# A change to a kernel

A Trainium2 kernel in Tile. Each change is traced through the code before it is run; then its result is given, and at the end why.

## The inputs

From the reference program:

~~~python
D_MODEL = 1024
BATCH = 1
SEQ = 256
DEPTH = 1
HEAD_DIM = 64
FOX_HEADS = 8
NSA_HEADS = 8
NSA_KV_HEADS = 2
CMP_BLOCK = 32
CMP_STRIDE = 16
CMP_HIDDEN = 256
SLC_BLOCK = 64
SLC_TOPK = 16
WINDOW = 512
Q_BLOCK = 128
N_GROUPS = 4
EXPERTS_PER_GROUP = 4
N_EXPERTS = N_GROUPS * EXPERTS_PER_GROUP
TOP_K_IN_GROUP = 2
D_EXPERT = 512
RMS_EPS = 1e-6
NEG_INF = -1e30
FORCE_SCORE = 1e4
FOX_W = FOX_HEADS * HEAD_DIM
NSA_W = NSA_HEADS * HEAD_DIM
NSA_KV_W = NSA_KV_HEADS * HEAD_DIM
IN_COLS = (FOX_W, FOX_W, FOX_W, FOX_HEADS,
           NSA_W, NSA_KV_W, NSA_KV_W, NSA_KV_W, NSA_KV_W, NSA_KV_W, NSA_KV_W, 3 * NSA_HEADS,
           D_MODEL, D_MODEL)
D_IN = sum(IN_COLS)
kernel_name = "hybrid_fox_nsa_hiermoe_block"
_drawn_inputs = setup_inputs
def setup_inputs(seed: int = 0) -> dict:
    key = jax.random.key(seed)
    ks = jax.random.split(key, 26)
    L = DEPTH
    def nrm(k, shape, scale):
        return jax.random.normal(k, shape, jnp.float32) * scale
    def gain(k, shape):
        return 1.0 + 0.02 * jax.random.normal(k, shape, jnp.float32)
    cmp_in = CMP_BLOCK * HEAD_DIM
    return {
        "x": nrm(ks[0], (BATCH, SEQ, D_MODEL), 1.0),
        "norm_mix_g": gain(ks[1], (L, D_MODEL)),
        "w_in": nrm(ks[2], (L, D_MODEL, D_IN), D_MODEL ** -0.5),
        "b_forget": jnp.linspace(1.0, 6.0, FOX_HEADS, dtype=jnp.float32)[None, :] + nrm(ks[3], (L, FOX_HEADS), 0.1),
        "fox_q_g": gain(ks[4], (L, HEAD_DIM)),
        "fox_k_g": gain(ks[5], (L, HEAD_DIM)),
        "nsa_q_g": gain(ks[6], (L, HEAD_DIM)),
        "nsa_k_g": gain(ks[7], (L, HEAD_DIM)),
        "cmp_k_w1": nrm(ks[8], (L, cmp_in, CMP_HIDDEN), cmp_in ** -0.5),
        "cmp_k_w2": nrm(ks[9], (L, CMP_HIDDEN, HEAD_DIM), CMP_HIDDEN ** -0.5),
        "cmp_k_pos": nrm(ks[10], (L, CMP_BLOCK, HEAD_DIM), 0.1),
        "cmp_v_w1": nrm(ks[11], (L, cmp_in, CMP_HIDDEN), cmp_in ** -0.5),
        "cmp_v_w2": nrm(ks[12], (L, CMP_HIDDEN, HEAD_DIM), CMP_HIDDEN ** -0.5),
        "cmp_v_pos": nrm(ks[13], (L, CMP_BLOCK, HEAD_DIM), 0.1),
        "w_fox_up": nrm(ks[14], (L, FOX_W, D_MODEL), FOX_W ** -0.5),
        "w_nsa_up": nrm(ks[15], (L, NSA_W, D_MODEL), NSA_W ** -0.5),
        "w_out": nrm(ks[16], (L, D_MODEL, D_MODEL), D_MODEL ** -0.5),
        "norm_ffn_g": gain(ks[17], (L, D_MODEL)),
        "w_group": nrm(ks[18], (L, D_MODEL, N_GROUPS), D_MODEL ** -0.5),
        "b_group": nrm(ks[19], (L, N_GROUPS), 0.01),
        "w_router": nrm(ks[20], (L, D_MODEL, N_EXPERTS), D_MODEL ** -0.5),
        "b_router": nrm(ks[21], (L, N_EXPERTS), 0.01),
        "w_gate": nrm(ks[22], (L, N_EXPERTS, D_MODEL, D_EXPERT), D_MODEL ** -0.5),
        "w_up": nrm(ks[23], (L, N_EXPERTS, D_MODEL, D_EXPERT), D_MODEL ** -0.5),
        "w_down": nrm(ks[24], (L, N_EXPERTS, D_EXPERT, D_MODEL), D_EXPERT ** -0.5),
    }
def setup_inputs(seed=0):
    import zlib
    import numpy as np
    out = dict(_drawn_inputs(seed))
    spreads = {}
    factors = {'norm_mix_g': 5.052,
     'fox_q_g': 8.0,
     'fox_k_g': 8.0,
     'nsa_q_g': 8.0,
     'nsa_k_g': 8.0,
     'cmp_k_pos': 5.161,
     'b_group': 46.36,
     'b_router': 55.927,
     'cmp_v_pos': 8.0,
     'norm_ffn_g': 8.0}
    for name, (base, spread) in spreads.items():
        noise = np.random.default_rng([zlib.crc32(name.encode()), seed]).standard_normal(out[name].shape)
        drawn = base * np.exp(spread * noise) if base else spread * noise
        out[name] = __import__('jax').numpy.asarray(drawn.astype(out[name].dtype))
    for name, factor in factors.items():
        out[name] = (out[name] * factor).astype(out[name].dtype)
    return out
~~~

## The kernel

This version passes the check below. Parts that the changes do not touch are left out, as marked.

~~~python
from contextlib import ExitStack
import concourse.bass as bass
import concourse.tile as tile
from concourse import mybir
from concourse.masks import make_identity
from concourse._compat import with_exitstack
F32 = mybir.dt.float32
F32R = mybir.dt.float32r
BF16 = mybir.dt.bfloat16
I32 = mybir.dt.int32
AF = mybir.ActivationFunctionType
ALU = mybir.AluOpType
# ... lines 13 to 16 left out
S = 256
D = 1024
# ... lines 19 to 23 left out
C_FQ, C_FK, C_FV, C_FF, C_NQ, C_KC, C_KW, C_GA, C_GB = 0, 512, 1024, 1536, 1544, 2056, 2568, 2848, 3872
@with_exitstack
def block_kernel(ctx, tc, a, out, dbg=None):
    nc = tc.nc
    V, A, G, T = nc.vector, nc.scalar, nc.gpsimd, nc.tensor
    stages = [ctx.enter_context(ExitStack()) for _ in range(7)]
    keep = ctx.enter_context(tc.tile_pool(name="keep", bufs=1))
    ps = ctx.enter_context(tc.tile_pool(name="ps", bufs=1, space=PSUM))
    names = {"o": ["o0"], "tp": ["tp0", "tp1"], "s": ["s0", "s1"], "z": ["z0", "z1", "z2"]}
    mws = [ctx.enter_context(tc.tile_pool(name="mw0", bufs=1, side="right"))]
# ... lines 34 to 37 left out
    act0 = stages[6].enter_context(tc.tile_pool(name="act0", bufs=1, reuse_waits="tile"))
    late = stages[2].enter_context(tc.tile_pool(name="late", bufs=1, reuse_waits="tile"))
    at = stages[1].enter_context(tc.tile_pool(name="at", bufs=1, reuse_waits="tile"))
    wk = stages[1].enter_context(tc.tile_pool(name="wk", bufs=2, reuse_waits="tile"))
    def bank(shape, kind, dt=F32):
        tag = names[kind].pop(0)
        names[kind].append(tag)
        return ps.tile(shape, dt, name=tag, tag=tag)
    def bcast(ap, n):
        return bass.AP(tensor=ap.tensor, offset=ap.offset, ap=[[0, 128], [1, n]])
    x_all = keep.tile([128, 2, D], F32, name="x", tag="x")
    x_sb = [x_all[:, t] for t in range(2)]
    gmr = at.tile([16, 128], F32, name="gmr")
    ident = keep.tile([128, 128], F32, name="ident")
    dist = at.tile([128, 256], F32, name="dist")
    w_in = a["w_in"][0].rearrange("(k p) n -> p k n", p=128)
# ... lines 54 to 60 left out
    def add_slots(pool, n):
        for _ in range(n):
            slots_.append((pool, f"m{len(slots_)}"))
    def load_expert(i):
        pr, m, c, e = i // 12, i // 4 % 3, i // 2 % 2, i % 2
        j, fine = i - sum(l < i for l in LATE), False
        if i in LATE:
            w = (wk, rt, lw)[LATE.index(i)].tile([128, 4, 512], F32, name="wl", tag=("gh", "yy", "wl")[LATE.index(i)])
        else:
# ... lines 70 to 72 left out
            if j < FINE:
                first.append(w)
        src = a[("w_gate", "w_up", "w_down")[m]][0, 2 * pr + e].rearrange("(k p) n -> p k n", p=128)
        src = src[:, c * 4:c * 4 + 4] if m < 2 else src[:, :, c * 512:c * 512 + 512]
        if i >= 90:
            rest.append((w, src))
            parts = () if e == 0 else ((0, 2), (2, 4)) if i < 95 else ((0, 2), (2, 3), (3, 4))
            for k0, k1 in parts:
                for w_, src_ in rest:
                    nc.sync.dma_start(out=w_[:, k0:k1], in_=src_[:, k0:k1])
            if e == 1:
                rest.clear()
        else:
            for k0, k1 in ((0, 2), (2, 4)) if fine else ((0, 4),):
                nc.sync.dma_start(out=w[:, k0:k1], in_=src[:, k0:k1])
        tiles.setdefault((2 * pr + e, m), {})[c] = w
    def rsqrt(y, v, n, nm):
        u = at.tile([128, 32], F32, name="rs_u", bufs=2)
        P = v.shape[0]
        V.tensor_scalar(y.bitcast(I32), v.bitcast(I32), -0.5, float(0x5f3759df), op0=ALU.mult, op1=ALU.add)
        for _ in range(3):
            V.scalar_tensor_tensor(u[:P, :n], y, -0.5, y, op0=ALU.mult, op1=ALU.mult)
            V.tensor_tensor(u[:P, :n], u[:P, :n], v, op=ALU.mult)
            V.scalar_tensor_tensor(y, u[:P, :n], 1.5, y, op0=ALU.add, op1=ALU.mult)
    def rms_ops(r):
# ... lines 98 to 100 left out
        return [lambda: V.tensor_scalar(y.bitcast(I32), v.bitcast(I32), -0.5, float(0x5f3759df), op0=ALU.mult, op1=ALU.add),
                lambda: (nw[0](), V.tensor_scalar(v4, v, 0.25, None, op0=ALU.mult)), ny,
                lambda: (nw[1](), V.tensor_scalar(v16, v, 0.0625, None, op0=ALU.mult)), ny, nw[2], ny]
    def split(Ht, Lt, src, eng=None):
        A.activation(Ht, src, AF.Copy)
        (eng or V).tensor_tensor(Lt, src, Ht.bitcast(F32), op=ALU.subtract)
# ... lines 107 to 114 left out
    line = []
    done_ = {"load": 0, "hi": 0, "lo": 0, "half": 0}
    def next_of(what):
        i = done_[what]
        done_[what] += 1
        return line[i] if i < len(line) else None
    def load(n=1):
        for _ in range(n):
            P = next_of("load")
            if P:
                P["raw"] = raw_of()
                nc.sync.dma_start(out=P["raw"], in_=P["ap"])
    def hi():
        P = next_of("hi")
        if P:
            P["H"] = piece_of("wH")
            A.activation(P["H"], P["raw"], AF.Copy)
    def lo(eng=None):
        P = next_of("lo")
        if P:
            P["L"] = piece_of("wL")
            (eng or V).tensor_tensor(P["L"], P["raw"], P["H"].bitcast(F32), op=ALU.subtract)
    def go():
        i = done_["half"]
        done_["half"] += 1
# ... lines 140 to 146 stand in the diff
                if k0 == 0:
# ... lines 148 to 176 stand in the diff
    hH = [pool.tile([128, 4, S], F32R, name="hH", tag="hH") for pool in (act0, act)]
    hL = [pool.tile([128, 4, S], F32R, name="hL", tag="hL") for pool in (act0, act)]
    st = at.tile([128, 2, 5], F32, name="st")
    rstd = at.tile([128, 2], F32, name="rstd")
    nrstd = at.tile([128, 2], F32, name="nrstd")
    spare = [mws[0].tile([128, 2, D], F32, name=f"m{i}", tag=f"m{i}") for i in range(5)]
    cdup = spare[0][:, 1].rearrange("p (t a e d) -> p t a e d", t=2, a=4, e=2)
    kraw = at.tile([128, 2, 2, 2, 64], F32, name="kraw")
    kss = at.tile([128, 2, 2, 2], F32, name="kss")
    v_s = at.tile([128, 2, 128], F32, name="v_s")
    v_w = at.tile([128, 2, 128], F32, name="v_w")
    warmer = keep.tile([128, 256], BF16, name="warmer")
    cold = bank([128, 512], "z")
    with tc.manual_schedule():
        nc.sync.dma_start(out=x_sb[0], in_=a["x"][0, 0:128, :])
# ... lines 192 to 194 left out
        for k in range(0, 8, 2):
            r = raw_of()
            Ht = piece_of("wH")
            nc.sync.dma_start(out=r, in_=w_in[:, k:k + 2, C_KC:C_KC + 512])
            if k == 0:
                nc.sync.dma_start(out=x_sb[1], in_=a["x"][0, 128:256, :])
            WA.append((Ht, r))
        rawB = []
        for i in range(2):
            r = spare[2 + i].rearrange("p a n -> p (a n)")[:, 0:1152].rearrange("p (k n) -> p k n", k=4)
            for c0, c1, c in ((C_KW, C_KW + 280, 0), (C_FF, C_FF + 8, 280)):
                nc.sync.dma_start(out=r[:, :, c:c + c1 - c0], in_=w_in[:, 4 * i:4 * i + 4, c0:c1])
            rawB.append(r)
        make_identity(nc, ident)
# ... lines 209 to 239 left out
        def heat(n):
            for i in range(n):
                T.matmul(cold[:, 0:256], warmer[:, 0:128], warmer, start=True, stop=True, skip_group_check=True)
        heat(16)
        p = bank([128, 512], "o")
        T.transpose(p[:, :16], gmr, ident[:16, :16])
        A.activation(gT, p[:, :16], AF.Copy)
        hp = {}
        def flip(k):
            hp[k] = bank([128, 256], ("tp", "s")[k % 2])
            for t in range(2):
                T.transpose(hp[k][:, t * 128:t * 128 + 128], x_sb[t][:, k * 128:(k + 1) * 128], ident)
        pA = [bank([128, 512], "z") for t in range(2)]
        def norm(src, k, ts):
            A.activation(hH[k // 4][:, k % 4, ts], src, AF.Copy, scale=g_mix[:, k:k + 1])
            V.scalar_tensor_tensor(hL[k // 4][:, k % 4, ts], src, g_mix[:, k:k + 1], hH[k // 4][:, k % 4, ts].bitcast(F32), op0=ALU.mult, op1=ALU.subtract)
        def mmA(k, t):
            (Ht, _), Lt = WA[k // 2], LA[k // 2]
            ts = slice(t * 128, t * 128 + 128)
            T.matmul(pA[t], hH[k // 4][:, k % 4, ts], Ht[:, k % 2], start=(k == 0), stop=False)
            T.matmul(pA[t], hH[k // 4][:, k % 4, ts], Lt[:, k % 2], start=False, stop=False)
            T.matmul(pA[t], hL[k // 4][:, k % 4, ts], Ht[:, k % 2], start=False, stop=(k == 7))
        LA = [piece_of("wL")]
        tl = [slice(t * 128, t * 128 + 128) for t in range(2)]
        def flip1(t):
            h = [bank([128, 128], ("tp", "s")[k]) for k in range(2)]
            for k in range(2):
                T.transpose(h[k], x_sb[t][:, k * 128:(k + 1) * 128], ident)
# ... lines 268 to 270 left out
        for k in range(2):
            norm(h1[k], k, tl[0])
            split(WA[0][0][:, k], LA[0][:, k], WA[0][1][:, k])
        mmA(0, 0)
        A.activation(spare[0][:, 0], x_sb[0], AF.Square, accum_out=st[:, 0, 0:1])
# ... lines 276 to 288 left out
        for k in range(2, 8, 2):
            for kk in (k, k + 1):
                norm(hp[kk], kk, slice(0, 256))
# ... lines 292 to 294 left out
            LA.append(piece_of("wL"))
            for kk in range(2):
                split(Ht[:, kk], LA[k // 2][:, kk], r[:, kk])
                if k == 6:
                    steps(2 + 9 * kk)
            if k == 2:
                A.activation(spare[0][:, 0], x_sb[1], AF.Square, accum_out=st[:, 1, 0:1])
            if k == 4:
                rms = [lambda: [V.tensor_scalar(st[:, t, 0:1], st[:, t, 0:1], 1.0 / D, EPS, op0=ALU.mult, op1=ALU.add) for t in range(2)]]
                rms += [lambda f=f: [g() for g in f] for f in zip(*(rms_ops(st[:, t]) for t in range(2)))]
                rms += [lambda: V.tensor_scalar(rstd, st[:, :, 1], -0.125, None, op0=ALU.mult),
# ... lines 306 to 313 left out
        for t in range(2):
            p, rs1 = pA[t], rstd[:, t:t + 1]
            A.activation(cdup[:, t], p[:, 0:256].rearrange("p (a d) -> p a d", a=4)[:, :, None, :].to_broadcast([128, 4, 2, 64]), AF.Copy, scale=rs1)
            A.activation(kraw[:, 0, t], p[:, 256:384].rearrange("p (g d) -> p g d", g=2), AF.Copy, scale=rs1)
            A.activation(v_s[:, t], p[:, 384:512], AF.Copy, scale=rs1)
    identb = keep.tile([128, 128], BF16, name="identb")
    V.tensor_copy(identb, ident)
    cmask = at.tile([128, 256], F32, name="cmask")
    V.tensor_scalar(cmask, dist, 0.0, BIG, op0=ALU.is_lt, op1=ALU.mult)
    tri = at.tile([128, 128], F32, name="tri")
    V.tensor_scalar(tri, dist[:, 128:256], 0.0, None, op0=ALU.is_le)
    ones = at.tile([128, 128], F32, name="ones")
    V.memset(ones, 1.0)
    alibi = at.tile([128, 8, 256], BF16, name="alibi")
    far = wk.tile([128, 256], F32, name="far", tag="ob")
    G.tensor_tensor(far, dist, cmask, op=ALU.add)
# ... lines 330 to 332 left out
    V.tensor_scalar(mcmp, dcmp, 0.0, BIG, op0=ALU.is_lt, op1=ALU.mult)
# ... lines 334 to 339 left out
    V.tensor_scalar(selt, selv, 2.5, None, op0=ALU.is_lt)
# ... lines 341 to 343 left out
    for i in range(4):
        r = slice(32 * i, 32 * i + 32)
        V.tensor_tensor(sel[r, i % 2], selv[r], selt[r], op=ALU.mult)
    hmt = at.tile([128, 8], F32, name="hmt")
    V.tensor_scalar(hmt, hm, 15.5, None, op0=ALU.is_lt)
    V.tensor_scalar(hm, hm, -0.5, None, op0=ALU.is_gt)
    V.tensor_tensor(hm, hm, hmt, op=ALU.mult)
    if FULL < CAP:
        V.memset(slot[:, FULL:], -1.0)
    before = keep.tile([128, 128], BF16, name="before")
    V.tensor_scalar(before, pmc, 0.0, None, op0=ALU.is_gt)
    V.scalar_tensor_tensor(before, identb, -1000.0, before, op0=ALU.mult, op1=ALU.add)
    oneb = warmer[:, 0:128]
    half = keep.tile([128, 2, 3], F32, name="half")
    V.memset(half, 0.0)
    V.memset(half[0:64, 0], 1.0)
    V.memset(half[64:128, 1], 1.0)
    smT = at.tile([128, 36], F32, name="smT")
    p = bank([128, 512], "tp")
    T.transpose(p[:, :36], small, ident[:36, :36])
    V.tensor_copy(smT, p[:, :36])
    gk_fox, gk_nsa = smT[:, 33:34], smT[:, 35:36]
    gq = at.tile([128, 2], F32, name="gq")
# ... lines 367 to 379 stand in the diff
    nqT = at.tile([128, 4, S], F32, name="nqT")
# ... lines 381 to 387 stand in the diff
    order = [i for i in range(96) if i not in LATE]
    bg = []
    bg2 = []
    def spot(n=1):
        for _ in range(n):
            if bg or bg2:
                (bg or bg2).pop(0)()
    def qk_heads(qT, gain):
        st_ = {}
        def squares(t):
            st_["sq"] = wk.tile([128, 8, 64], F32, name="sqq", bufs=1)
            A.activation(st_["sq"], st_["raw"][t], AF.Square)
        def sums(t):
            V.tensor_reduce(st_["ss"][:, t], st_["sq"], axis=AX.X, op=ALU.add)
        def roots():
            ssf = st_["ss"].rearrange("p t h -> p (t h)")
            V.tensor_scalar(ssf, ssf, 1.0 / 64, EPS, op0=ALU.mult, op1=ALU.add)
            st_["rs"] = wk.tile([128, 2, 8], F32, name="qrs")
            rsqrt(st_["rs"].rearrange("p t h -> p (t h)"), ssf, 16, "q")
        def scaled(t):
            V.tensor_tensor(st_["raw"][t], st_["raw"][t], st_["rs"][:, t, :, None].to_broadcast([128, 8, 64]), op=ALU.mult)
        def turned(t):
            p = bank([128, 4, 128], "tp")
            for j in range(4):
                T.transpose(p[:, j], st_["raw"][t][:, 2 * j:2 * j + 2].rearrange("p a d -> p (a d)"), ident)
            A.activation(qT[:, :, t * 128:t * 128 + 128], p, AF.Copy, scale=gain)
        def done(t, p):
            if t == 0:
                st_["raw"] = [wk.tile([128, 8, 64], F32, name="qraw", bufs=2) for _ in range(2)]
                st_["ss"] = wk.tile([128, 16], F32, name="qss").rearrange("p (t h) -> p t h", t=2)
            A.activation(st_["raw"][t], p.rearrange("p (h d) -> p h d", h=8), AF.Copy, scale=rstd[:, t:t + 1])
            if t == 0:
                bg.append(lambda: squares(0))
            else:
                bg.extend([lambda: (sums(0), squares(1)), nothing, lambda: (sums(1), roots()), lambda: (scaled(0), scaled(1)), nothing,
                           lambda: turned(0), lambda: turned(1)])
        return done
# ... lines 425 to 449 stand in the diff
            for t, c in ((0, slice(0, 128)), (1, slice(128, 384))):
                for i in (1, 0):
                    r = slice(64 * i, 64 * i + 64)
                    T.matmul(ps_[i][:, c], nqT[r, pr, t * 128:t * 128 + 128], kSW[r, b, g, 0:128 * (t + 1)], start=True, stop=True)
        return dict(scores=scores, more=[[alibi[:, 2 * pr + i, 128:256], alibi[:, 2 * pr + i]] for i in range(2)],
                    gate=ng[:, :, 2 * pr:2 * pr + 2, 1 + b].rearrange("p t h -> p h t"),
                    vs=[[vb[:, k, g * 64:g * 64 + 64] for k in range(2)]] * 2, first=b == 0, cmp=pr if b else None, out=oB if b else None, pr=pr)
    def fox_unit(pr):
        def scores(ps_):
            for t, c in ((0, slice(0, 128)), (1, slice(128, 384))):
                n, ts = 128 * (t + 1), slice(t * 128, t * 128 + 128)
                rs_ = [(i, slice(64 * i, 64 * i + 64), 2 * pr + i) for i in (1, 0)]
                for i, r, h in rs_:
                    T.matmul(ps_[i][:, c], sel[r, 0, h:h + 1].to_broadcast([64, 128]), pbf[r, 0:n], start=True, stop=False)
                    T.matmul(ps_[i][:, c], pbf[r, ts], sel[r, 1, h:h + 1].to_broadcast([64, n]), start=False, stop=False)
                for i, r, h in rs_:
                    T.matmul(ps_[i][:, c], fqT[r, pr, ts], fkT[r, pr, 0:n], start=False, stop=True)
        return dict(scores=scores, more=[[cmask[:, 128:256], cmask]] * 2, gate=None,
                    vs=[[v_f[:, k, (2 * pr + i) * 64:(2 * pr + i) * 64 + 64] for k in range(2)] for i in range(2)], first=True, cmp=None, out=oA, pr=pr)
    cols = (slice(0, 128), slice(128, 384))
    obank = [None]
    def u_scores(u):
        ps_ = [bank([128, 512], "s") for i in range(2)]
        u["scores"](ps_)
        u["mx"] = wk.tile([128, 2, 2], F32, name="mx", bufs=4)
        u["sm"] = wk.tile([128, 2, 2], F32, name="sm", bufs=4)
        u["sc"] = [wk.tile([128, 384], F32, name="sc", bufs=4) for i in range(2)]
        for t in range(2):
            for i in (1, 0):
                V.tensor_tensor_reduce(u["sc"][i][:, cols[t]], ps_[i][:, cols[t]], u["more"][i][t], 1.0, BIG * 10, ALU.add, ALU.min, u["mx"][:, i, t:t + 1])
    def u_exps(u):
        for t in range(2):
            for i in (1, 0):
                sc = u["sc"][i][:, cols[t]]
                A.activation(sc, sc, AF.Exp, scale=-1.0, bias=u["mx"][:, i, t:t + 1], accum_out=u["sm"][:, i, t:t + 1])
# ... lines 485 to 492 left out
    def u_turn(u):
        u["PT"] = []
        for i in range(2):
            p = bank([128, 384], "tp")
            for j in range(3):
                T.transpose(p[:, 128 * j:128 * j + 128], u["sc"][i][:, 128 * j:128 * j + 128], ident)
            PT = wk.tile([128, 384], F32, name="PT", bufs=4)
            A.activation(PT, p, AF.Copy)
            u["PT"].append(PT)
    def u_av(u):
        if u["first"]:
            obank[0] = bank([128, 256], "o")
        o, last = obank[0], u["out"] is not None
        u["o"] = o
        for k, c, cs in ((0, slice(0, 256), slice(0, 256)), (1, slice(256, 384), slice(128, 256))):
            for i in (1, 0):
                T.matmul(o[64 * i:64 * i + 64, cs], u["vs"][i][k], u["PT"][i][:, c], start=(u["first"] and k == 0),
                         stop=(last and k == 1 and u["cmp"] is None), tile_position=(0, 64 * i), skip_group_check=True)
    def u_out(u):
        if u["out"] is None:
            return
        o = u["o"]
        if u["cmp"] is not None:
            T.matmul(o, vblk[:, 2 * u["pr"]:2 * u["pr"] + 2].rearrange("p a d -> p (a d)"), pcT, start=False, stop=True, skip_group_check=True)
        u["ob"] = wk.tile([128, S], F32, name="ob")
        A.activation(u["ob"], o, AF.Copy)
# ... lines 519 to 536 stand in the diff
        WO[i, c] = {"ap": wo[:, 2 * i:2 * i + 2, 512 * c:512 * c + 512]}
        line.append(WO[i, c])
    w1 = [a[nm][0].rearrange("(h j p) f -> p j h f", p=128, h=2) for nm in ("cmp_k_w1", "cmp_v_w1")]
    w1t = {}
    def load_w1(j):
        w1t[j] = []
        for kv in range(2):
            r = spare[(4, 1)[j // 2 % 2]][:, kv].rearrange("p (h j f) -> p h j f", h=2, j=2)
            for hf in range(2):
                nc.sync.dma_start(out=r[:, hf], in_=w1[kv][:, j:j + 2, hf])
            w1t[j].append(r)
    with tc.manual_schedule():
        load(2)
        load_w1(0)
        load(2)
        load_w1(2)
        pB = [bank([128, 512], "z") for t in range(2)]
        WB = []
        def splitB(i):
            Ht, Lt = piece_of("wH"), piece_of("wL")
            split(Ht[:, :, :288], Lt[:, :, :288], rawB[i // 2][:, i % 2 * 2:i % 2 * 2 + 2])
            WB.append((Ht, Lt))
        def mmB(i):
            for t in range(2):
                for k in (2 * i, 2 * i + 1):
                    Hk, Lk = (w[:, k % 2, :288] for w in WB[i])
                    ts = slice(t * 128, t * 128 + 128)
                    T.matmul(pB[t][:, :288], hH[k // 4][:, k % 4, ts], Hk, start=(k == 0), stop=False)
                    T.matmul(pB[t][:, :288], hH[k // 4][:, k % 4, ts], Lk, start=False, stop=False)
                    T.matmul(pB[t][:, :288], hL[k // 4][:, k % 4, ts], Hk, start=False, stop=(k == 7))
# ... lines 567 to 572 left out
        sqk = wk.tile([128, 8, 64], F32, name="sqq", bufs=1)
        def cdup_turn(i):
            p = bank([128, 2, 256], "tp")
            for j in range(2):
                for t in range(2):
                    T.transpose(p[:, j, t * 128:t * 128 + 128], cdup[:, t, 2 * i + j].rearrange("p a d -> p (a d)"), ident)
            return p
        def blocks(kv):
            for e in range(2):
                r = slice(64 * e, 64 * e + 64)
# ... lines 583 to 585 left out
                V.tensor_tensor(dst, src, posT[r, kv][:, None, None, :].to_broadcast([64, 2, 15, 16]), op=ALU.add)
        ph = bank([128, 512], "o")
        def mlp(j):
            for jj in range(2):
                for kv in (1, 0):
                    for hf in range(2):
                        o = 64 * hf + 32 * kv
                        T.matmul(ph[o:o + 32, 0:256], blkT[:, kv, hf * 8 + j + jj].rearrange("p g n -> p (g n)"), w1t[j][kv][:, hf, jj],
                                 start=(j + jj == 0), stop=(j + jj == 7), tile_position=(0, o), skip_group_check=True)
# ... lines 595 to 602 left out
        for i in range(2):
            A.activation(cT[:, 2 * i:2 * i + 2], pc[i], AF.Copy)
# ... lines 605 to 611 left out
        for t in range(2):
            p, rs1 = pB[t], rstd[:, t:t + 1]
            A.activation(kraw[:, 1, t], p[:, 0:128].rearrange("p (g d) -> p g d", g=2), AF.Copy, scale=rs1)
            A.activation(v_w[:, t], p[:, 128:256], AF.Copy, scale=rs1)
            A.activation(ngate[:, t], p[:, 256:280], AF.Exp, scale=nrstd[:, t:t + 1])
            V.scalar_tensor_tensor(ffr[:, t], p[:, 280:288], rs1, bfo, op0=ALU.mult, op1=ALU.add)
        fe = wk.tile([128, 16], F32, name="fe", bufs=1)
        gjunk = wk.tile([128, 1], F32, name="gjunk", bufs=1)
        fu = wk.tile([128, 16], F32, name="fu", bufs=1)
# ... lines 621 to 623 left out
        def kk_turn(b):
            p = bank([128, 2, 2, 128], "tp")
            for t in range(2):
                for g in range(2):
                    T.transpose(p[:, g, t], kdup[:, b * 4 + t * 2 + g].rearrange("p a d -> p (a d)"), ident)
            A.activation(kSW[:, b], p.rearrange("p g t k -> p g (t k)"), AF.Copy, scale=gk_nsa)
# ... lines 630 to 640 left out
        def k_sums():
            V.tensor_reduce(kssf, sqk, axis=AX.X, op=ALU.add)
            V.tensor_scalar(kssf, kssf, 1.0 / 64, EPS, op0=ALU.mult, op1=ALU.add)
        def k_scaled():
            for i in range(2):
                V.tensor_tensor(kdup[:, :, i], krf, krs[:, :, None].to_broadcast([128, 8, 64]), op=ALU.mult)
        def f_table():
            V.tensor_scalar(fu, fe, 1.0, None, op0=ALU.add)
            A.activation(fl, fu, AF.Ln)
            A.activation(gjunk, fl[:, 0:1], AF.Exp)
        def gates_():
            V.tensor_scalar(ngate, ngate, 1.0, None, op0=ALU.add)
            V.reciprocal(ngate, ngate)
        half_a(lambda: blocks(1))
        half_b(lambda: A.activation(sqk, krf, AF.Square), lambda: A.activation(fe, fe, AF.Exp))
# ... lines 656 to 664 left out
        half_a(spot)
        kk_turn(1)
        half_b(spot)
        mlp(4)
        half_a(spot, spot)
        mlp(6)
        hb = wk.tile([64, 256], F32, name="hb", tag="PT", bufs=4)
        A.activation(hb, ph[64:128, 0:256], AF.Copy)
        hs = wk.tile([64, 256], F32, name="hs", tag="PT", bufs=4)
        ge = wk.tile([64, 256], F32, name="ge", tag="PT", bufs=4)
        def gelu():
            V.tensor_tensor(hs, ph[0:64, 0:256], hb, op=ALU.add)
            V.tensor_tensor(ge, hs, hs, op=ALU.mult)
            V.tensor_scalar(ge, ge, 0.044715, 1.0, op0=ALU.mult, op1=ALU.add)
            V.tensor_tensor(ge, ge, hs, op=ALU.mult)
            A.activation(ge, ge, AF.Tanh, scale=0.7978845608028654)
        half_b(spot, gelu)
        half_a(spot)
        half_b(spot, spot, lambda: V.scalar_tensor_tensor(ge, ge, 1.0, hs, op0=ALU.add, op1=ALU.mult))
        hT = wk.tile([128, 2, 64], F32, name="hT", bufs=1)
        hTv = at.tile([128, 2, 2, 4, 16], F32, name="hTv")
        pw = {}
        def g_turn():
# ... lines 688 to 691 left out
            V.tensor_copy(hTv, hT[:, :, 32:64].rearrange("p f (g n) -> p f g n", g=2)[:, :, :, None, :].to_broadcast([128, 2, 2, 4, 16]))
        def c_in():
            p = pw[0] = bank([128, 512], "tp")
# ... lines 695 to 698 left out
            A.activation(ks_, p[0:32, 0:64], AF.Square, accum_out=kcst[:, 0:1])
        vblk = at.tile([128, 8, 64], F32, name="vblk", tag="kraw")
        kcst = wk.tile([32, 2], F32, name="kcst", bufs=1)
        kcn = wk.tile([32, 2, 64], F32, name="kcn", bufs=1)
        kcT = at.tile([128, 32], F32, name="kcT")
        scT = wk.tile([128, 2, 256], F32, name="sqq", bufs=1)
        s_c = at.tile([128, 2, 8, 16], F32, name="s_c", tag="hTv")
        scf = s_c.rearrange("p t h n -> p (t h) n")
        mc = wk.tile([128, 16], F32, name="mc", bufs=1)
        pcT = at.tile([128, S], F32, name="pcT", tag="dist")
        cum = wk.tile([128, 2, 8], F32, name="cum", bufs=1)
        cpart = at.tile([128, 2, 2, 64], BF16, name="cpart")
        pbf = at.tile([128, S], BF16, name="pbf")
        ks_ = wk.tile([32, 64], F32, name="kcs", bufs=1)
        def c_root():
            V.tensor_scalar(kcst[:, 0:1], kcst[:, 0:1], 1.0 / 64, EPS, op0=ALU.mult, op1=ALU.add)
            rsqrt(kcst[:, 1:2], kcst[:, 0:1], 1, "kc")
            V.tensor_scalar(kcn, pw[0][0:32, None, 0:64].to_broadcast([32, 2, 64]), kcst[:, 1:2], None, op0=ALU.mult)
            V.tensor_tensor(vblk, pw[0][:, None, 64:128].to_broadcast([128, 8, 64]), hm[:, :, None].to_broadcast([128, 8, 64]), op=ALU.mult)
        def c_turn():
            p = bank([128, 512], "tp")
            T.transpose(p[:, 0:32], kcn.rearrange("p a d -> p (a d)"), ident[:32, :32])
            V.tensor_scalar(kcT, p[:, 0:32], gk_nsa, None, op0=ALU.mult)
        def c_scores():
            p = bank([128, 2, 256], "tp")
            for qd in range(2):
                for i in (1, 0, 3, 2):
                    h = 4 * qd + i
                    r = slice(64 * (h % 2), 64 * (h % 2) + 64)
                    T.matmul(p[32 * i:32 * i + 32, qd], kcT[r], nqT[r, h // 2], start=True, stop=True, tile_position=(64 * (h % 2), 32 * i))
            A.activation(scT, p, AF.Copy)
        def c_bias():
            p = bank([128, 2, 2, 4, 2, 16], "tp")
            for qd in range(2):
                for t in range(2):
                    T.transpose(p[:, qd, t].rearrange("p i g n -> p (i g n)"), scT[:, qd, t * 128:t * 128 + 128], ident)
            for qd in range(2):
                V.tensor_tensor(s_c[:, :, 4 * qd:4 * qd + 4], p[:, qd, :, :, qd], alic[:, :, 4 * qd:4 * qd + 4], op=ALU.add)
        def c_exp():
            V.tensor_reduce(mc, scf, axis=AX.X, op=ALU.min)
            V.tensor_tensor(scf, scf, mc[:, :, None].to_broadcast([128, 16, 16]), op=ALU.subtract)
            A.activation(scf, scf, AF.Exp, scale=-1.0)
        def c_norm():
            V.tensor_reduce(mc, scf, axis=AX.X, op=ALU.add)
# ... lines 743 to 745 left out
            V.tensor_tensor(mct, mct, anyv[:, :, None].to_broadcast([128, 2, 8]), op=ALU.mult)
            V.tensor_tensor(scf, scf, mc[:, :, None].to_broadcast([128, 16, 16]), op=ALU.mult)
        def c_out():
            p = bank([128, 2, 128], "tp")
            for t in range(2):
                T.transpose(p[:, t], s_c[:, t].rearrange("p h n -> p (h n)"), ident)
            V.tensor_copy(pcT, p.rearrange("p t k -> p (t k)"))
        def f_log():
            V.scalar_tensor_tensor(fu, fu, -1.0, fe, op0=ALU.add, op1=ALU.subtract)
            V.tensor_tensor(fu, fl, fu, op=ALU.subtract)
            V.scalar_tensor_tensor(fl, ff2, 0.0, fu, op0=ALU.min, op1=ALU.subtract)
        def f_sum():
            p = bank([128, 512], "tp")
            T.matmul(p[:, 0:8], tri, fl[:, 0:8], start=True, stop=True)
            T.matmul(p[:, 8:16], ones, fl[:, 0:8], start=True, stop=False)
# ... lines 761 to 770 left out
        def f_turn():
            pb = bank([128, 2, 128], "tp", BF16)
# ... lines 773 to 775 left out
        bg[:] = [g_turn, c_in, c_root, nothing, c_turn, c_scores, c_bias, c_exp, c_norm, nothing, c_out] + bg
        bg2.extend([f_log, f_sum, nothing, f_turn])
# ... lines 778 to 780 left out
        for n in range(len(units) + 1):
# ... lines 782 to 793 left out
            spot()
# ... lines 795 to 797 left out
            spot()
# ... lines 799 to 811 left out
            spot()
# ... lines 813 to 818 left out
            spot()
            hi()
        assert len(bg) < 3 and not bg2, (len(bg), len(bg2))
        stages[1].close()
        mws.append(ctx.enter_context(tc.tile_pool(name="mw1", bufs=1, side="right", reuse_waits="tile")))
        add_slots(mws[1], NS[1])
        mixH = [pool.tile([128, 4, S], F32R, name="mixH", tag="hH") for pool in (act0, act)]
        mixL = [pool.tile([128, 4, S], F32R, name="mixL", tag="hL") for pool in (act0, act)]
        for i in range(8):
            go()
            lo()
            load()
            spot()
            go()
            hi()
            spot()
            if i < NS[1]:
                load_expert(order[EARLY])
                EARLY += 1
# ... lines 838 to 844 stand in the diff
    add_slots(mws[2], NS[2])
    rt = ctx.enter_context(tc.tile_pool(name="rt", bufs=1, side="right", reuse_waits="tile"))
    xm = x_sb
    def small_(shape, nm, dt=F32):
        return rt.tile(shape, dt, name=nm)
    xTt = rt.tile([128, 2, 8, 128], F32, name="xT", tag="yy")
    xT = [xTt[:, t] for t in range(2)]
    xH = [rt.tile([128, D], F32R, name="xH0")]
    xL = [rt.tile([128, D], F32R, name="xL0")]
    ssq = small_([128, 2, 4], "ssq")
    rs = small_([128, 2, 8], "rs")
    lg = small_([128, 2, 20], "lg")
    beat = small_([128, 2, 5, 4, 4], "beat")
    V.memset(beat, 0.0)
    cnt = small_([128, 2, 20], "cnt")
# ... lines 860 to 863 left out
    def onehot(d, t, e0, n):
        V.tensor_tensor(d[:, t].rearrange("p (e c) -> p e c", e=n), slot[:, None, :].to_broadcast([128, n, CAP]),
                        rank[t][:, e0:e0 + n, None].to_broadcast([128, n, CAP]), op=ALU.is_equal)
    def route_ops(t):
        l5, b = lg[:, t].rearrange("p (g e) -> p g e", e=4), beat[:, t]
        bf = b.rearrange("p g i j -> p g (i j)")
        def block(i, j, op):
            S2 = [128, 5, 2, 2]
            return lambda: V.tensor_tensor(b[:, :, i:i + 2, j:j + 2], l5[:, :, None, j:j + 2].to_broadcast(S2),
                                           l5[:, :, i:i + 2, None].to_broadcast(S2), op=op)
# ... lines 874 to 876 left out
        return [lambda: V.scalar_tensor_tensor(lg[:, t], ros[t][:, 0:20], rs[:, t, 1:2], brt, op0=ALU.mult, op1=ALU.add),
                block(2, 0, ALU.is_ge), pairs(1, 0, ALU.is_ge), block(0, 2, ALU.is_gt), pairs(0, 1, ALU.is_gt),
                lambda: V.tensor_reduce(cnt[:, t], b.rearrange("p g i j -> p (g i) j"), axis=AX.X, op=ALU.add),
                lambda: V.tensor_scalar(ohg[:, t], cnt[:, t, 0:4], 0.5, None, op0=ALU.is_lt),
                lambda: V.scalar_tensor_tensor(Cm[:, t], cnt[:, t, 4:20].rearrange("p (g e) -> p g e", e=4), 1.5,
                                               ohg[:, t, :, None].to_broadcast([128, 4, 4]), op0=ALU.is_lt, op1=ALU.mult)]
    def flip4(t, c):
        p = bank([128, 4, 128], "tp")
        for j in range(4):
            T.transpose(p[:, j], xm[t][:, (4 * c + j) * 128:(4 * c + j) * 128 + 128], ident)
        return p
    def flip2(i):
        p = bank([128, 2, 128], "tp")
        for j in range(2):
            T.transpose(p[:, j], xm[1][:, (2 * i + j) * 128:(2 * i + j) * 128 + 128], ident)
        A.activation(xT[1][:, 2 * i:2 * i + 2], p, AF.Copy)
    def logits(t, k0, k1):
        for k in range(k0, k1):
            T.matmul(ros[t][:, 0:20], xT[t][:, k], wr[:, k], start=(k == 0), stop=(k == 7))
    def square(t, c0, c1, i):
        A.activation(junk[:, c0 % 512:c0 % 512 + c1 - c0], xm[t][:, c0:c1], AF.Square, accum_out=ssq[:, t, i:i + 1])
    py = [bank([128, 512], "s") for t in range(2)]
    pz = [bank([128, 512], "z") for i in range(3)]
    def zpart(t, c0, c1):
        return pz[0][:, c0:c1] if t == 0 else pz[1 + c0 // 256][:, c0 % 256:c0 % 256 + c1 - c0]
    def evac(t, c0, c1):
        src = zpart(t, c0 - 512, c1 - 512) if c0 >= 512 else py[t]
        V.scalar_tensor_tensor(xm[t][:, c0:c1], src, 0.5, x_sb[t][:, c0:c1], op0=ALU.mult, op1=ALU.add)
    def more_slots(i, *ended):
        for j in ended:
            stages[j].close()
        mws.append(ctx.enter_context(tc.tile_pool(name=f"mw{i}", bufs=1, side="right", reuse_waits="tile")))
        add_slots(mws[i], NS[i])
    def piece(i, c):
        r = raw_of()
        nc.sync.dma_start(out=r, in_=wo[:, 2 * i:2 * i + 2, 512 * c:512 * c + 512])
        Ht = piece_of("wH")
        Lt = piece_of("wL")
        split(Ht, Lt, r)
        WO[i, c] = {"H": Ht, "L": Lt}
    def mm(i, c, t, c0=0, c1=512):
        if c and t == 1 and c1 - c0 > 256:
            return mm(i, c, t, 0, 256), mm(i, c, t, 256, 512)
        for k in (2 * i, 2 * i + 1):
            Hk, Lk = (WO[i, c][w][:, k % 2, c0:c1] for w in "HL")
            ts = slice(t * 128, t * 128 + 128)
            o = zpart(t, c0, c1) if c else py[t]
            T.matmul(o, mixH[k // 4][:, k % 4, ts], Hk, start=(k == 0), stop=False, skip_group_check=True)
            T.matmul(o, mixH[k // 4][:, k % 4, ts], Lk, start=False, stop=False, skip_group_check=True)
            T.matmul(o, mixL[k // 4][:, k % 4, ts], Hk, start=False, stop=(k == 7), skip_group_check=True)
    for i, c in ((0, 0), (1, 0), (0, 1), (1, 1)):
        for t in range(2):
            mm(i, c, t)
        lo()
        hi()
    more_slots(3, 6)
    for i in (2, 3):
        piece(i, 0)
        for t in range(2):
            mm(i, 0, t)
    for t in range(2):
        evac(t, 0, 512)
    for i in (2, 3):
        piece(i, 1)
    ros = [bank([128, 40], nm) for nm in ("o", "s")]
    rank = [r[:, 20:36] for r in ros]
    junk = bank([128, 512], "s")
    names["s"].reverse()
    more_slots(4, 5)
    more_slots(5, 3, 4)
    lw_ = ctx.enter_context(ExitStack())
    lw = lw_.enter_context(tc.tile_pool(name="lw", bufs=1, side="right", reuse_waits="tile"))
    p = flip4(0, 0)
    A.activation(xT[0][:, 0:4], p, AF.Copy)
    p = flip4(1, 0)
    A.activation(xT[1][:, 0:4], p, AF.Copy)
    for t in range(2):
        square(t, 0, 512, 0)
    A.activation(xH[0][:, 0:512], xm[0][:, 0:512], AF.Copy)
    V.tensor_tensor(xL[0][:, 0:512], xm[0][:, 0:512], xH[0][:, 0:512].bitcast(F32), op=ALU.subtract)
    mm(2, 1, 0)
    mm(3, 1, 0)
# ... lines 959 to 961 left out
    for t in range(2):
        V.tensor_scalar(rs[:, t, 5:6], ssq[:, t, 0:1], 1.0 / D, EPS, op0=ALU.mult, op1=ALU.add)
    mm(2, 1, 1, 0, 256)
    mm(3, 1, 1, 0, 256)
    p = flip4(0, 1)
    mm(2, 1, 1, 256, 512)
    A.activation(xT[0][:, 4:8], p, AF.Copy)
    logits(0, 4, 8)
    mm(3, 1, 1, 256, 512)
# ... lines 971 to 973 left out
    A.activation(xH[0][:, 512:], xm[0][:, 512:], AF.Copy)
    V.tensor_tensor(xL[0][:, 512:], xm[0][:, 512:], xH[0][:, 512:].bitcast(F32), op=ALU.subtract)
    V.scalar_tensor_tensor(rs[:, 0, 0:1], ssq[:, 0, 1:2], 1.0 / D, rs[:, 0, 5:6], op0=ALU.mult, op1=ALU.add)
# ... lines 977 to 979 left out
    with tc.manual_schedule():
        def root_ops(t, i):
            v, y, u, q = (rs[:, t, j:j + 1] for j in range(4))
            return [lambda: A.activation(q, ssq[:, t, i:i + 1], AF.Sqrt, scale=1.0 / D, bias=rs[:, t, 5:6]),
# ... lines 984 to 993 left out
        V.scalar_tensor_tensor(rs[:, 1, 5:6], ssq[:, 1, 1:2], 1.0 / D, rs[:, 1, 5:6], op0=ALU.mult, op1=ALU.add)
# ... lines 995 to 997 left out
        def keep_warm(n):
            for i in range(n):
                T.matmul(warm[:, 0:256], identb, warmer, start=True, stop=True, skip_group_check=True)
# ... lines 1001 to 1004 left out
        V.scalar_tensor_tensor(rs[:, 1, 0:1], ssq[:, 1, 2:3], 1.0 / D, rs[:, 1, 5:6], op0=ALU.mult, op1=ALU.add)
# ... lines 1006 to 1008 left out
        wk = ctx.enter_context(tc.tile_pool(name="wk2", bufs=1, reuse_waits="tile"))
        for i in LATE[:2]:
            load_expert(i)
        slots_.append((keep, "x"))
        xH.append(act.tile([128, D], F32R, name="xH1"))
        xL.append(act.tile([128, D], F32R, name="xL1"))
        A.activation(xH[1], xm[1], AF.Copy)
# ... lines 1016 to 1019 left out
        Sr = wk.tile([128, 2, 4 * CAP], F32R, name="one4")
# ... lines 1021 to 1023 left out
        for c in (slice(0, 512), slice(512, 1024)):
            V.tensor_tensor(xL[1][:, c], xm[1][:, c], xH[1][:, c].bitcast(F32), op=ALU.subtract)
        xg = wk.tile([128, 8, 256], F32, name="xg")
        parts = [((0,), "s"), ((1,), "tp"), ((2, 3), "tp"), ((4, 5), "z"), ((6, 7), "z")]
        gp = [bank([128, len(ks), 256], nm) for ks, nm in parts]
        def gmm(i, t):
            ks = parts[i][0]
            for j, k in enumerate(ks):
                cs = slice(k * 128, k * 128 + 128)
                T.matmul(gp[i][:, j], xH[t][:, cs], Sr[:, t], start=(t == 0 and j == 0), stop=False, skip_group_check=True)
                T.matmul(gp[i][:, j], xL[t][:, cs], Sr[:, t], start=False, stop=(t == 1), skip_group_check=True)
# ... lines 1035 to 1048 left out
        for i, (ks, _) in enumerate(parts):
            gmm(i, 1)
            for j, k in enumerate(ks):
                if i % 2 == 0:
                    V.tensor_scalar(xg[:, k], gp[i][:, j], g_ffn[:, k:k + 1], None, op0=ALU.mult)
                else:
                    A.activation(xg[:, k], gp[i][:, j], AF.Copy, scale=g_ffn[:, k:k + 1])
# ... lines 1056 to 1068 left out
    V.tensor_reduce(gm, gl, axis=AX.X, op=ALU.max)
    pc_ = bank([128, 16], "tp")
# ... lines 1071 to 1073 left out
    V.tensor_reduce(most, pc_, axis=AX.X, op=ALU.max)
# ... lines 1075 to 1077 left out
    V.tensor_tensor(ge_, gl, gm[:, :, None].to_broadcast(B4), op=ALU.subtract)
# ... lines 1079 to 1084 left out
    V.tensor_reduce(em, ein, axis=AX.X, op=ALU.max)
# ... lines 1086 to 1095 left out
    V.tensor_reduce(gs, ge_, axis=AX.X, op=ALU.add)
    V.tensor_tensor(ws, ws, gs, op=ALU.mult)
# ... lines 1098 to 1111 left out
    def gather(q):
# ... lines 1113 to 1116 left out
        for k in range(0, 8, 2):
            p = bank([128, 2, 256], "tp")
            for j in range(2):
                cs = slice((k + j) * 128, (k + j) * 128 + 128)
# ... lines 1121 to 1152 left out
    def scatter(yHL, ST, c0, n, first=False, stop=False):
# ... lines 1154 to 1163 left out
    def down(pr, f, p, c0, n=512, both=(0, 1)):
# ... lines 1165 to 1175 left out
    def expert_pair(pr, pend):
# ... lines 1177 to 1209 left out
        for c0 in (0, 512):
# ... lines 1211 to 1218 left out
        if pr == 0:
            lw_.close()
            wk1.append(ctx.enter_context(tc.tile_pool(name="wk3", bufs=1, side="right", reuse_waits="tile")))
# ... lines 1222 to 1229 left out
        A.activation(sg, pg, AF.Silu, scale=c[:, 1:2])
# ... lines 1231 to 1252 left out
        def leave(t, c0, n, more=None, eng=None):
# ... lines 1254 to 1297 left out
    with tc.If(n_most > FULL):
# ... lines 1299 to 1311 left out
        with tc.For_i(0, 16, 1) as e:
# ... lines 1313 to 1324 left out
            for t in range(2):
                ts = slice(t * 128, t * 128 + 128)
# ... lines 1327 to 1336 left out
                for hf in range(2):
                    cs = slice(hf * 512, hf * 512 + 512)
# ... lines 1339 to 1362 left out
~~~

## The check

Each version is built for the chip and then run in the instruction-level simulator with its race detector on. The run must end, and the outputs must be finite and agree with the reference within bounds. A version can fail by a data race, a semaphore race, a deadlock, NaN or inf, wrong values, a read of memory that it has not written, or a refusal by the build. The simulator fills memory that was never written with NaN and refuses most reads of bytes that still belong to an earlier tile. Tile gives a tile its slot at its first write; tiles of one tag take their slots in the order in which the code first writes them, while other ready work may be reordered; a deadlock over slots is found when the kernel is built.

## Change 1, to the kernel above

~~~diff
--- before.py
+++ after.py
@@ -140,7 +140,7 @@
         if i < 2 * len(line):
             P = line[i // 2]
             P["mm"](i % 2, P)
-    def row_chunk(c0, done):
+    def row_chunk(ap, K, lH, lL, done):
         p = []
         def mm(k0):
             def f(t, P):
@@ -148,29 +148,11 @@
                     p.append(bank([128, 512], "z"))
                 ts = slice(t * 128, t * 128 + 128)
                 for k in (k0, k0 + 1):
-                    T.matmul(p[t], hH[k // 4][:, k % 4, ts], P["H"][:, k - k0], start=(k == 0), stop=False)
-                    T.matmul(p[t], hH[k // 4][:, k % 4, ts], P["L"][:, k - k0], start=False, stop=False)
-                    T.matmul(p[t], hL[k // 4][:, k % 4, ts], P["H"][:, k - k0], start=False, stop=(k == 7))
-                if k0 == 6:
+                    T.matmul(p[t], lH[k // 4][:, k % 4, ts], P["H"][:, k - k0], start=(k == 0), stop=False)
+                    T.matmul(p[t], lH[k // 4][:, k % 4, ts], P["L"][:, k - k0], start=False, stop=False)
+                    T.matmul(p[t], lL[k // 4][:, k % 4, ts], P["H"][:, k - k0], start=False, stop=(k == K - 1))
+                if k0 == K - 2:
                     done(t, p[t])
-            return f
-        for k0 in range(0, 8, 2):
-            line.append({"ap": w_in[:, k0:k0 + 2, c0:c0 + 512], "mm": mm(k0)})
-    def col_chunk(ap, K, rH, rL, done):
-        p = []
-        def mm(k0):
-            def f(jj, P):
-                if k0 == 0:
-                    p.append(bank([128, 2, 256], "z"))
-                for k in (k0, k0 + 1):
-                    for j in (2 * jj, 2 * jj + 1):
-                        o = p[jj][:, j % 2]
-                        cs = slice(j * 128, j * 128 + 128)
-                        T.matmul(o, P["H"][:, k - k0, cs], rH[k // 4][:, k % 4], start=(k == 0 and j % 2 == 0), stop=False, skip_group_check=True)
-                        T.matmul(o, P["H"][:, k - k0, cs], rL[k // 4][:, k % 4], start=False, stop=False, skip_group_check=True)
-                        T.matmul(o, P["L"][:, k - k0, cs], rH[k // 4][:, k % 4], start=False, stop=(k == K - 1), skip_group_check=True)
-                if k0 == K - 2:
-                    done(jj, p[jj])
             return f
         for k0 in range(0, K, 2):
             line.append({"ap": ap[:, k0:k0 + 2], "mm": mm(k0)})
@@ -367,13 +349,8 @@
     V.tensor_scalar(gq, smT[:, 32:36:2], -0.125, None, op0=ALU.mult)
     gq_fox, gq_nsa = gq[:, 0:1], gq[:, 1:2]
     posT = smT[:, 0:32].rearrange("p (k j) -> p k j", k=2)
-    dg = wk.tile([128, 2, 128], F32, name="dg", tag="ob")
-    for t in range(2):
-        V.tensor_scalar(dg[:, t], ident, rstd[:, t:t + 1], None, op0=ALU.mult)
-    p = bank([128, 256], "tp")
-    T.matmul(p, ones, dg.rearrange("p t k -> p (t k)"), start=True, stop=True)
-    rb = late.tile([128, 256], F32, name="rb")
-    A.activation(rb, p, AF.Copy)
+    hrstd = at.tile([128, 2], F32, name="hrstd")
+    V.tensor_scalar(hrstd, rstd, 0.5, None, op0=ALU.mult)
     ngate = at.tile([128, 2, 24], F32, name="ngate")
     ffr = at.tile([128, 2, 8], F32, name="ffr")
     ng = ngate.rearrange("p t (h b) -> p t h b", b=3)
@@ -381,7 +358,7 @@
     fqT = at.tile([128, 4, S], F32, name="fqT", tag="e3")
     fkT = at.tile([128, 4, S], F32, name="fkT", tag="e2")
     v_f = at.tile([128, 2, 512], F32, name="v_f")
-    tg = [late.tile([128, 8, S], F32, name=f"tg{i}") for i in range(2)]
+    tg = [late.tile([128, 2, D], F32, name=f"tg{i}") for i in range(2)]
     oA = [late.tile([128, 4, S], F32R, name=f"oA{i}") for i in range(2)]
     oB = [late.tile([128, 4, S], F32R, name=f"oB{i}") for i in range(2)]
     kSW = at.tile([128, 2, 2, 256], F32, name="kSW")
@@ -425,25 +402,26 @@
     def nothing():
         pass
     def gate_done(i, hf):
-        def done(jj, p):
-            g_ = tg[i][:, 4 * hf + 2 * jj:4 * hf + 2 * jj + 2]
-            V.tensor_tensor(g_, p, rb[:, None, :].to_broadcast([128, 2, S]), op=ALU.mult)
-            bg.append(lambda: A.activation(g_, g_, AF.Tanh, scale=0.5))
+        def done(t, p):
+            A.activation(tg[i][:, t, 512 * hf:512 * hf + 512], p, AF.Tanh, scale=hrstd[:, t:t + 1])
         return done
     def fv_done(t, p):
         A.activation(v_f[:, t], p, AF.Copy, scale=rstd[:, t:t + 1])
-    def gate_chunk(i, hf):
-        c0 = (C_GA, C_GB)[i] + 512 * hf
-        col_chunk(w_in[:, :, c0:c0 + 512], 8, hH, hL, gate_done(i, hf))
     def up_done(i, hf):
-        def done(jj, p):
-            c = slice(4 * hf + 2 * jj, 4 * hf + 2 * jj + 2)
-            m = tg[i][:, c]
+        def done(t, p):
+            c = slice(512 * hf, 512 * hf + 512)
+            m = tg[i][:, t, c]
             V.scalar_tensor_tensor(m, m, 1.0, p, op0=ALU.add, op1=ALU.mult)
             if i == 0:
-                V.tensor_tensor(m, m, tg[1][:, c], op=ALU.add)
-                split(mixH[hf][:, 2 * jj:2 * jj + 2], mixL[hf][:, 2 * jj:2 * jj + 2], m)
+                V.tensor_tensor(m, m, tg[1][:, t, c], op=ALU.add)
+                bg.extend([nothing, lambda: mix_turn(hf, t)])
         return done
+    def mix_turn(hf, t):
+        p = bank([128, 4, 128], "tp")
+        for j in range(4):
+            T.transpose(p[:, j], tg[0][:, t, 512 * hf + 128 * j:512 * hf + 128 * j + 128], ident)
+        ts = slice(t * 128, t * 128 + 128)
+        split(mixH[hf][:, :, ts], mixL[hf][:, :, ts], p)
     def nsa_unit(pr, b):
         g, vb = pr // 2, (v_s, v_w)[b]
         def scores(ps_):
@@ -519,18 +497,13 @@
     def u_parts(u):
         if u["out"] is not None:
             split(u["out"][0][:, u["pr"]], u["out"][1][:, u["pr"]], u["ob"])
-    row_chunk(C_NQ, qk_heads(nqT, gq_nsa))
-    row_chunk(C_FQ, qk_heads(fqT, gq_fox))
-    gate_chunk(0, 0)
-    row_chunk(C_FK, qk_heads(fkT, gk_fox))
-    row_chunk(C_FV, fv_done)
-    gate_chunk(0, 1)
-    gate_chunk(1, 0)
-    gate_chunk(1, 1)
+    for c0, done in ((C_NQ, qk_heads(nqT, gq_nsa)), (C_FQ, qk_heads(fqT, gq_fox)), (C_GA, gate_done(0, 0)), (C_FK, qk_heads(fkT, gk_fox)),
+                     (C_FV, fv_done), (C_GA + 512, gate_done(0, 1)), (C_GB, gate_done(1, 0)), (C_GB + 512, gate_done(1, 1))):
+        row_chunk(w_in[:, :, c0:c0 + 512], 8, hH, hL, done)
     for i, nm, oX in ((1, "w_nsa_up", oB), (0, "w_fox_up", oA)):
         for hf in range(2):
             wu = a[nm][0].rearrange("(k p) n -> p k n", p=128)
-            col_chunk(wu[:, :, 512 * hf:512 * hf + 512], 4, oX[0:1], oX[1:2], up_done(i, hf))
+            row_chunk(wu[:, :, 512 * hf:512 * hf + 512], 4, oX[0:1], oX[1:2], up_done(i, hf))
     wo = a["w_out"][0].rearrange("(k p) n -> p k n", p=128)
     WO = {}
     for i, c in ((0, 0), (1, 0), (0, 1), (1, 1)):
@@ -838,7 +811,7 @@
         V.tensor_tensor(wr, wr, g_ffn[:, :, None].to_broadcast([128, 8, 20]), op=ALU.mult)
         G.tensor_scalar(wr, wr, -0.5, None, op0=ALU.mult)
     root = late.tile([128, 1], F32, name="root")
-    A.activation(root, tg[1][:, 7, 0:1], AF.Square)
+    A.activation(root, tg[1][:, 1, D - 1:D], AF.Square)
     A.activation(root, root, AF.Sqrt)
     stages[2].close()
     mws.append(ctx.enter_context(tc.tile_pool(name="mw2", bufs=1, side="right", reuse_waits="tile")))
~~~

### Trace

1. The hunks, in order.
 - `row_chunk` takes `(ap, K, lH, lL, done)`. `col_chunk` is removed.
 - `dg`, its matmul into a "tp" bank, and `rb` (1 KiB of `late`) go. `hrstd` [128,2] comes into `at`.
 - `tg` becomes [128, 2, D], token-major.
 - `gate_done` runs one ACT Tanh straight from PSUM and adds nothing to `bg`.
 - `up_done` works on `tg[i][:, t, c]`; for `i == 0` it queues `nothing` and `mix_turn(hf, t)` on `bg`.
 - `mix_turn` is new: four transposes into a "tp" bank, then a `split` into `mixH[hf]`, `mixL[hf]` at columns `ts`.
 - The chunk list becomes a loop, and the up projections use `row_chunk` with K = 4.
 - `root` reads `tg[1][:, 1, D - 1:D]`.

2. `row_chunk` with K = 8. The pieces are k0 = 0, 2, 4, 6. At k0 = 0 each call t = 0, 1 appends a "z" bank; start is at k = 0, stop at k = 7, and `done` runs at k0 = 6. The output is [128 tokens, 512], 2 KiB, one bank. Two "z" banks per chunk were also taken by `col_chunk`, so the rotation over z0..z2 is unchanged. The group now has the whole bank to itself with one start, so no other group's written bits are cleared.

3. `row_chunk` with K = 4. `lH = oX[0:1]`, so `lH[k // 4]` is `lH[0]` for k = 0..3. The stationary operand `[:, k % 4, ts]` is [128,128] F32R, and the moving one `P["H"][:, k - k0]` is [128,512] F32R. Stop falls at k = 3, and `done` at k0 = 2. The contraction runs over the 512 rows of the up weight, in the same (k p) order as before. This matches.

4. Does the gate keep its value? Formerly p was multiplied by `rb`, rstd along the token columns, and Tanh took scale 0.5. Now the tokens are partitions and `scale=hrstd[:, t:t + 1]` carries 0.5·rstd per partition. `hrstd` is written by the Vector line right after `posT`, before any gate. A [128,1] SBUF scale is legal, and ScalarE may read PSUM. The product is the same.

5. Are there readers of the removed names? `rb` was used only by the old `gate_done`, and `dg` only by its matmul; `gate_chunk` has no printed caller left. `tg` is 2·1024·4 = 8 KiB per partition, as 8·256·4 was. Space falls by about 1 KiB in `late`, against a small tile in `at`, so no sum is needed. `root` reads element 1023 of t = 1 in `tg[1]`, which `gate_done(1, 1)` and `up_done(1, 1)` write. It is covered.

6. `up_done` arithmetic. For i = 1, `tg[1]` becomes (tanh + 1)·p. For i = 0, the same in `tg[0]`, plus `tg[1][:, t, c]`, whose two chunks come earlier in `line`. `V.scalar_tensor_tensor` has one PSUM tensor, which the Trainium skill's PSUM page allows.

7. `mix_turn` layout. Transposing `tg[0][:, t, 512*hf + 128*j ...]` gives features on partitions and tokens on columns in `p[:, j]`. `split` writes `mixH[hf][:, :, ts]`, both sides [128,4,128]. `mm` reads `mixH[k // 4][:, k % 4, ts]`, the same indexing. `p` is 4·128·4 = 2 KiB, one bank. The Vector subtraction has p in PSUM and `Ht` in SBUF. `hf` and `t` are bound as arguments of `done` and its maker, so the lambda does not see a later value.

8. Is every `mix_turn` emitted? The old code did the `split` inside `done`, but it now depends on `spot()`. The final loop has eight trips of `go, lo, load, spot, go, hi, spot`, hence 16 halves and 16 spots.
 `line` holds 8·4 = 32 pieces for the input chunks, 4·2 = 8 for the up chunks, then the WO pieces, which have no "mm" key. An 81st `go` would look up `P["mm"]` on a WO piece and fail; fewer than 80 would leave an up projection undone. So the passing code makes exactly 80 calls, and with `tg` released by `stages[2].close()` just after, the loop's last `go` is half 79. The loop covers halves 64..79.

9. The trips by hand, with `bg` empty at the start (the assertion allows up to two entries, which would only delay matters).
 - Trips 0 to 3, halves 64..71: the i = 1 chunks queue nothing.
 - Trip 4, halves 72, 73: k0 = 0 of (0, hf 0), no `done`.
 - Trip 5: half 74 queues [nothing, mt(0,0)]; the spot pops `nothing`. Half 75 adds [nothing, mt(0,1)]; the spot runs mt(0,0).
 - Trip 6, halves 76, 77: the spots pop `nothing`, then mt(0,1). `bg` is empty.
 - Trip 7: half 78 queues [nothing, mt(1,0)]; the spot pops `nothing`. Half 79 adds [nothing, mt(1,1)]; the last spot runs mt(1,0).
 `bg` ends as [nothing, mt(1,1)].

10. Does anything drain it? The line after `EARLY += 1` is 838, and the hunk prints 838 to 844: `wr`, `G.tensor_scalar`, `root`, two activations, `stages[2].close()`, `mws.append`. None calls `spot` or pops `bg`. The printed lines from there to the first reader have no `spot` either. Lines 860 to 863 and 874 to 876 are left out; the diff adds nothing there, and `tg[0]`, which mt(1,1) reads, is already released by then.

11. Who reads the missing bytes? `mixH[1][:, :, 128:256]` and `mixL[1][:, :, 128:256]` have no other writer. After the (0,·), (1,·) pieces come `piece(2, 0)` and `mm(2, 0, 1)`, with k = 4, 5: `T.matmul(o, mixH[1][:, 0, 128:256], Hk, ...)`. `mixH[1]` took the "hH" slot of `act` at its first write, in mt(1,0), which covered columns 0:128 only. Columns 128:256 still hold `hH[1]`'s data, and `mixL[1]` likewise `hL[1]`'s. The matmul reads bytes of an earlier tile, which the simulator refuses. If it were let through, the second 128 tokens would get a wrong half of w_out's contraction.

12. Remaining places. Overwriting `hH[0]` in mt(0,0) follows every gate matmul in program order, and Tile orders the slot. The gates now leave fewer entries in `bg`, so `assert len(bg) < 3` is not endangered. `mix_turn` uses "tp" banks, free of held results in that loop.

13. Weighing. The algebra and operands hold, but the queue ends one entry short on every schedule, because emission is fixed at build time. The first consequence met is the stationary read of `mixH[1][:, 0, 128:256]`, another tile's data. Wrong values would be second, only if that read were tolerated. The forecast is a refused read.

Verdict before the run: it reads memory that it has not written, or goes out of bounds (chance of passing: 5 in 100).

### Result

The version read memory that it had not written, or went out of bounds.

~~~text
RuntimeError: Attempt to read data for sbuf tensor mixH_2008 (id: 325) accessed memory that's potentially conflicting with
  - hH_97 (line 159, id: 12)
~~~

## Trying a fix

Steps 9 to 11 found it: `mix_turn(1, 1)` stays in `bg`. `mixH_2008` (id 325) is then `mixH[1]`, read at columns 128:256, and `hH_97` (id 12), created at changed-file line 159, is the earlier tile `hH[1]` still owning them. The closures must be emitted before `stages[2].close()`.

~~~diff
--- before.py
+++ after.py
@@ -809,4 +809,5 @@
                 load_expert(order[EARLY])
                 EARLY += 1
+        spot(len(bg))
         V.tensor_tensor(wr, wr, g_ffn[:, :, None].to_broadcast([128, 8, 20]), op=ALU.mult)
         G.tensor_scalar(wr, wr, -0.5, None, op0=ALU.mult)
~~~

`spot(len(bg))` runs once after the eight trips and emits both remaining entries, so all four quarters of `mixH` and `mixL` are written while `tg[0]` is still live. It takes one more "tp" bank, 2 KiB, whose earlier users are already emitted, and no SBUF. What remains is a fault hidden behind the refused read, such as a numerical bound or a wait in the new transposes; the traced layout and arithmetic make that unlikely. Chance of passing: 85 in 100.

The patched version passed the check.

The run confirms that emitting what was left in `bg` closes the fault; the patched version was not run on a chip, and the pass does not show how many entries were left. It is a cure; the last `mix_turn` gives up the gap that `nothing` made. "must be emitted before `stages[2].close()`" is too strong: the first reader, `mm(2, 0, 1)`, comes later, and a tile's release waits for its accessors.

## Why change 1 failed

The check states the deciding rule: the simulator refuses most reads of bytes that still belong to an earlier tile, and the matmul's read of `mixH[1]` is one of them. A tile takes its slot at its first write, so a part of it that is left unwritten stays the earlier tile's. Before the change `done` called `split` itself, so each half of the `i == 0` up projection wrote its own part of the mix without any pop.

By the code, a chip would be harmed: old `hH` and `hL` values would enter the w_out product for tokens 128 to 255 (not run).

The trace in hindsight. The forecast was right, by the real cause. Steps 9 to 11 decided it: the hand count leaves `nothing` and `mix_turn(1, 1)`, and the reader is followed to `mixH[1]`.

Step 10 is false in "is already released by then": a tile's release depends on all its accessors, so closing the pool in the code does not free `tg[0]` ahead of a read emitted later. Step 8 leans on the same release; what supports its placing of the last `go` is that no later `go` is printed. Step 13 is false in "one entry short": two entries are left, as step 9 counts, and one of them is a `mix_turn`.

The 80 calls in step 8 were inferred, because lines were left out. The empty `bg` in step 9 was assumed, but the printed assertion allows at most two entries, and the two spots of trip 0 would pop them long before half 74, so they would not even delay the later ones. Step 10 also rested on unseen lines. The refused read, and the pass of the patched version, settle that the queue was not drained in time.

To carry over. When work that was done in a callback is moved to a queue that is popped a fixed number of times, count entries and pops through the last trip, and check that every queued write is emitted before its first reader.
